# A change to a kernel

A Trainium2 kernel in Tile. Each change is traced through the code before it is run; then its result is given, and at the end why.

## The inputs

From the reference program:

~~~python
D_MODEL = 1024
BATCH = 1
SEQ = 1024
DEPTH = 1
MIX_WIDTH = D_MODEL
SB_HEADS = 8
SB_HEAD_DIM = 64
SB_WIDTH = SB_HEADS * SB_HEAD_DIM
SB_SCALE = SB_HEAD_DIM ** -0.5
MLA_HEADS = 4
QK_NOPE = 128
QK_ROPE = 64
V_DIM = 128
Q_LORA = 256
KV_LORA = 128
MLA_WIDTH = MLA_HEADS * V_DIM
MLA_SCALE = (QK_NOPE + QK_ROPE) ** -0.5
ROPE_BASE = 10000.0
IN_COLS = 3 * SB_WIDTH + Q_LORA + KV_LORA + QK_ROPE
D_FF = 4 * D_MODEL
BLOCK_Q = 128
NORM_EPS = 1e-6
_first_inputs = first_inputs
_narrow_inputs = first_inputs
DEPTH_2 = 2
BLOCK = 128
HEAD_DIM = 64
N_HEADS_FOX = 16
N_HEADS_DIL = 16
WIDTH_FOX = N_HEADS_FOX * HEAD_DIM
WIDTH_DIL = N_HEADS_DIL * HEAD_DIM
DIL_PATTERNS = ((128, 1), (512, 4), (2048, 16))
N_HEADS_RET = 4
RET_QK_DIM = 256
RET_V_DIM = 512
RET_CHUNK = 128
ROT_BASE = 10000.0
EPS = 1e-6
NEG = -1e30
N_EVEN = (DEPTH_2 + 1) // 2
N_ODD = DEPTH_2 // 2
EVEN_IN = 4 * WIDTH_FOX + N_HEADS_FOX + 4 * WIDTH_DIL
EVEN_MIX = WIDTH_FOX + WIDTH_DIL
f32 = jnp.float32
def setup_inputs(seed=0):
    out = dict(first_inputs(seed))
    for name, value in second_inputs(seed + 1).items():
        if name != "x":
            out[name + "_2"] = value
    return out
def setup_inputs(seed=0):
    import zlib
    import numpy as np
    out = dict(_drawn_inputs(seed))
    spreads = {}
    factors = {'even_norm_2': 8.0, 'even_b_f_2': 3.947, 'odd_norm_2': 64.0, 'final_norm_2': 7.38}
    for name, (base, spread) in spreads.items():
        noise = np.random.default_rng([zlib.crc32(name.encode()), seed]).standard_normal(out[name].shape)
        drawn = base * np.exp(spread * noise) if base else spread * noise
        out[name] = __import__('jax').numpy.asarray(drawn.astype(out[name].dtype))
    for name, factor in factors.items():
        out[name] = (out[name] * factor).astype(out[name].dtype)
    return out
~~~

## The kernel

This version passes the check below. Parts that the changes do not touch are left out, as marked.

~~~python
import itertools
from contextlib import ExitStack
import numpy as np
import concourse.bass as bass
import concourse.tile as tile
from concourse import mybir
F32 = mybir.dt.float32
F32R = mybir.dt.float32r
I32 = mybir.dt.int32
AF = mybir.ActivationFunctionType
ALU = mybir.AluOpType
PSUM = bass.MemoryType.PSUM
DRAM = bass.MemoryType.DRAM
P = 128
S = 1024
D = 1024
KD = D // P
NQ = S // P
HALF = 512
EPS = 1e-6
NEG = -1e30
MAGIC = 12582912.0
MLA_SCALE = 192.0 ** -0.5
def _pieces(w):
    return [(0, w)] if w <= HALF else [(0, w // 2), (w // 2, w // 2)]
CFG = dict(a_ps=(2,2,2,2), c_ps=(2,3,2,1), c_spread="ddsssttodd", seq1='s0 a0 q1 s1 q2 v1 w0 s2 c0 c1 c2 c3 q3', seq2='p s3 m0', seq3='m1 g2 m2 g3 m3', sb_abs=(0, 1, 2, 3, 4, 5, 6, 7), whi='act', oy='l', a_w=6, b_w=9, c_w=6, d_w=7, o_w=6, a_sq='vp', a_spread='ddsstttdd', vfirst=0, hp=2000, hpe=2000, c_pp=0, c_pt=3, c_vp=9, c_hp=2, a_pp=0, a_pt=2, a_st=2, a_sp=2, a_hp=2, a_f=1, a_hl=1, c_st=2, c_sp=2, d_sp=2, d_stp=1, d_sa=1, d_kt=1, w=7, c_y=('uh7','ul7'), a_R=1, a_ang='angle', a_msq='', d_late=1, d_fin=((0,4),(4,6),(6,8)), d_sc="vvvvvvpp", d_out="ddssttoo", d_at=0, d_order3=(2,3,0,1),d_il=0, d_first=0, d_order=(2,3,0,1), d_ps=(2,2,2,2))
def _run(*steps):
    steps = list(steps)
    while steps:
        for s in list(steps):
            if next(s, steps) is steps:
                steps.remove(s)
class _Tags:
    def __init__(self, pool, rest=None, **tags):
        self.pool, self.rest, self.tags = pool, rest, {k: itertools.cycle(v) for k, v in tags.items()}
    def tile(self, shape, dt, tag, name):
        if tag in self.tags:
            return self.pool.tile(shape, dt, tag=next(self.tags[tag]), name=name)
        return self.rest.tile(shape, dt, tag=tag, name=name)
class _Net:
    def __init__(self, tc, ins, out):
        self.tc, self.nc, self.i, self.out = tc, tc.nc, ins, out
        self.n = 0
        self.banks = []
        self.whi = "act"
    def name(self, s):
        self.n += 1
        return f"{s}_{self.n}"
    def pool(self, ctx, bufs=1, **k):
        return ctx.enter_context(self.tc.tile_pool(name=self.name("pool"), bufs=bufs, reuse_waits="tile", **k))
    def t(self, pool, tag, shape=(P, S), dt=F32, name=None):
        return pool.tile(list(shape), dt, tag=tag, name=self.name(name or tag))
    def load(self, out, in_):
        self.nc.sync.dma_start(out=out, in_=in_)
    def psum(self, ctx, d, s=0, t=0, o=0):
        mk = lambda n: self.pool(ctx, n, space=PSUM) if n else None
        self.dps, self.sps, self.tps, self.ops = mk(d), mk(s), mk(t), mk(o)
        self.banks = []
    def spread(self, names):
        self.banks = [{"s": self.sps, "t": self.tps, "o": self.ops, "d": self.dps}[c] for c in names]
    def bank(self):
        pool = self.banks.pop(0) if self.banks else self.dps
        return self.t(pool, "b", (P, HALF), name="dense")
    def weights(self, ctx, n=6):
        self.wp = self.pool(ctx, n)
    def weight(self, src, nk, m, hi_eng=None, lo_eng="pool"):
        st = self.t(self.wp, "w", (P, nk * m), name="wst")
        self.load(st, src)
        hi, lo = [self.t(self.wp, "w", (P, nk * m), F32R, name=n) for n in ("whi", "wlo")]
        self.split(hi, lo, st, hi_eng or self.whi, lo_eng)
        return [x.rearrange("p (k m) -> p k m", k=nk) for x in (hi, lo)]
    def split(self, hi, lo, src, hi_eng="act", lo_eng="dve"):
        nc = self.nc
        if hi_eng == "act":
            nc.scalar.activation(out=hi, in_=src, func=AF.Copy)
        else:
            nc.vector.tensor_copy(out=hi, in_=src)
        if lo_eng == "pool":
            nc.gpsimd.tensor_tensor(out=lo, in0=src, in1=hi.bitcast(F32), op=ALU.subtract)
        else:
            nc.vector.tensor_tensor(out=lo, in0=src, in1=hi.bitcast(F32), op=ALU.subtract)
    def padd(self, out, a, b, op=ALU.add):
        self.nc.gpsimd.tensor_tensor(out=out, in0=a, in1=b, op=op)
    def add(self, eng, out, a, b, op=ALU.add):
        (self.nc.vector if eng == "v" else self.nc.gpsimd).tensor_tensor(out=out, in0=a, in1=b, op=op)
    def flip(self, out, src):
        self.nc.tensor.transpose(out, src, self.ident)
    def mm3(self, ps, ah, al, bh, bl):
        nc, n = self.nc, len(ah)
        for k in range(n):
            nc.tensor.matmul(out=ps, lhsT=ah[k], rhs=bh[k], start=k == 0, stop=False)
            nc.tensor.matmul(out=ps, lhsT=ah[k], rhs=bl[k], start=False, stop=False)
            nc.tensor.matmul(out=ps, lhsT=al[k], rhs=bh[k], start=False, stop=k == n - 1)
    def project(self, src, u, evac, m=P, halves=range(2), **kw):
        uh, ul = u
        nk = len(uh)
        wh, wl = src if isinstance(src, list) else self.weight(src, nk, m, **kw)
        for h in halves:
            ps = self.bank()
            sl = slice(h * HALF, (h + 1) * HALF)
            self.mm3(ps[:m], [wh[:, k, :] for k in range(nk)], [wl[:, k, :] for k in range(nk)],
                     [uh[k][:, sl] for k in range(nk)], [ul[k][:, sl] for k in range(nk)])
            with self.tc.high_priority(offset=CFG['hpe']):
                evac(ps[:m], sl)
    def weight_t(self, src, nk, ncol, **kw):
        kk, w = min(nk, 1024 // ncol), []
        for k0 in range(0, nk, kk):
            wh, wl = self.weight(src[:, k0 * ncol:(k0 + kk) * ncol], kk, ncol, **kw)
            w += [(wh[:, k, :], wl[:, k, :]) for k in range(kk)]
        return w
    def project_t(self, *a, **kw):
        _run(self.project_t_steps(*a, **kw))
    def project_t_steps(self, src, u, evac, ncol=256, **kw):
        uh, ul = u
        nk = len(uh)
        w = src if isinstance(src, list) else self.weight_t(src, nk, ncol, **kw)
        per = HALF // ncol
        for t0 in range(0, NQ, per):
            bank = self.bank()
            for t in range(t0, t0 + per):
                ps = bank[:, (t - t0) * ncol:(t - t0 + 1) * ncol]
                ts = slice(t * P, (t + 1) * P)
                self.mm3(ps, [a[:, ts] for a in uh], [a[:, ts] for a in ul], [a for a, _ in w], [b for _, b in w])
            with self.tc.high_priority(offset=CFG['hpe']):
                for t in range(t0, t0 + per):
                    evac(t, bank[:, (t - t0) * ncol:(t - t0 + 1) * ncol])
            yield
    def values(self, src, u, rcol, dst, dv=64, **kw):
        nc = self.nc
        def evac(t, ps):
            pv = ps.rearrange("p (h d) -> p h d", d=dv)
            hi, lo = dst(t)
            if rcol is None:
                nc.scalar.activation(out=hi, in_=pv, func=AF.Copy)
                nc.vector.tensor_tensor(out=lo, in0=pv, in1=hi.bitcast(F32), op=ALU.subtract)
            else:
                r = rcol[:, t:t + 1]
                nc.scalar.activation(out=hi, in_=pv, func=AF.Copy, scale=r)
                nc.vector.scalar_tensor_tensor(out=lo, in0=pv, scalar=r, in1=hi.bitcast(F32),
                                               op0=ALU.mult, op1=ALU.subtract)
        self.project_t(src, u, evac, **kw)
    def scaled_split(self, src, g, uh, ul):
        nc = self.nc
        nc.scalar.activation(out=uh, in_=src, func=AF.Copy, scale=g)
        nc.vector.scalar_tensor_tensor(out=ul, in0=src, scalar=g, in1=uh.bitcast(F32),
                                       op0=ALU.mult, op1=ALU.subtract)
    def sumsq(self, src, acc, first, tmp, g=1.0, engs="pp"):
        nc = self.nc
        if first:
            nc.scalar.activation(out=acc, in_=src, func=AF.Square, scale=g)
        else:
            for h in range(2):
                sl = slice(h * HALF, (h + 1) * HALF)
                sq = self.t(tmp, "sq", (P, HALF))
                nc.scalar.activation(out=sq, in_=src[:, sl], func=AF.Square, scale=g)
                self.add(engs[h], acc[:, sl], acc[:, sl], sq)
    def rstd(self, out, x, n, t0, t1):
        nc = self.nc
        nc.vector.tensor_scalar(out=t0, in0=x, scalar1=1.0 / n, scalar2=EPS, op0=ALU.mult, op1=ALU.add)
        nc.scalar.activation(out=t1, in_=t0, func=AF.Ln)
        nc.scalar.activation(out=out, in_=t1, func=AF.Exp, scale=-0.5)
        nc.vector.tensor_tensor(out=t1, in0=out, in1=out, op=ALU.mult)
        nc.vector.tensor_tensor(out=t1, in0=t1, in1=t0, op=ALU.mult)
        nc.vector.tensor_scalar(out=t1, in0=t1, scalar1=-0.5, scalar2=1.5, op0=ALU.mult, op1=ALU.add)
        nc.vector.tensor_tensor(out=out, in0=out, in1=t1, op=ALU.mult)
    def rstd_col(self, accs, n, r, ts=range(NQ), scale=None):
        ps = self.bank()
        for t in ts:
            for j, a in enumerate(accs):
                self.nc.tensor.matmul(out=ps[:, t:t + 1], lhsT=a[:, t * P:(t + 1) * P], rhs=self.ones,
                                      start=j == 0, stop=j == len(accs) - 1)
        sl = slice(ts[0], ts[-1] + 1)
        x = ps[:, sl]
        if scale is not None:
            y = self.t(self.cols, "rc2", (P, NQ))[:, sl]
            self.nc.vector.tensor_tensor(out=y, in0=scale[:, sl], in1=scale[:, sl], op=ALU.mult)
            self.nc.vector.tensor_tensor(out=y, in0=x, in1=y, op=ALU.mult)
            x = y
        self.rstd(r[:, sl], x, n, self.t(self.cols, "rc0", (P, NQ))[:, sl], self.t(self.cols, "rc1", (P, NQ))[:, sl])
    def rows(self, r, R, ts=range(NQ)):
        for t0 in range(ts[0], ts[-1] + 1, 4):
            ps, n = self.bank(), min(4, ts[-1] + 1 - t0)
            for t in range(n):
                self.nc.tensor.matmul(out=ps[:, t * P:(t + 1) * P], lhsT=r[:, t0 + t:t0 + t + 1].to_broadcast([P, P]),
                                      rhs=self.ident, start=True, stop=True)
            self.nc.scalar.activation(out=R[:, t0 * P:(t0 + n) * P], in_=ps[:, 0:n * P], func=AF.Copy)
    def stack(self, dst, a, b, sl=slice(0, S)):
        self.load(dst[0:64, sl].bitcast(F32), a)
        self.load(dst[64:128, sl].bitcast(F32), b)
    def scores(self, qb, terms):
        w = S - qb * P
        for off, pw in _pieces(w):
            ps = self.t(self.sps, "b", (P, HALF), name="score")
            for j, (q, k) in enumerate(terms):
                self.nc.tensor.matmul(out=ps[:, 0:pw], lhsT=q[:, qb * P:(qb + 1) * P],
                                      rhs=k[:, qb * P + off:qb * P + off + pw],
                                      start=j == 0, stop=j == len(terms) - 1)
            yield off, pw, ps[:, 0:pw]
    def prob(self, qb):
        if self.ptag:
            return self.t(self.pp, f"p{qb}", (P, S - qb * P), name="p")
        return self.t(self.pp, "p")
# ... lines 203 to 208 left out
        for j, (off, pw, ps) in enumerate(self.scores(qb, terms)):
# ... lines 210 to 220 left out
    def sticks(self, qb, terms, mask):
# ... lines 222 to 225 left out
        for off, pw, ps in self.scores(qb, terms):
# ... lines 227 to 238 left out
        return z
    def mix(self, qp, ps, vterms):
        nc = self.nc
        o = self.t(self.ops, "b", (P, HALF), name="mixed")[:, 0:2 * P]
# ... lines 243 to 269 left out
    def head64(self, terms, mask, probs, vt, hv, od, a):
        nc = self.nc
        for qp in range(NQ // 2):
            ps = [probs(2 * qp + i, terms, mask) for i in range(2)]
            vterms = lambda kb: [(vt[kb][:, hv].rearrange("p a d -> p (a d)"), x) for x in "hl"]
            o = self.mix(qp, ps, vterms)
            d = od[64 * a:64 * a + 64, 2 * qp * P:(2 * qp + 2) * P]
            nc.scalar.activation(out=d, in_=o[0:64], func=AF.Copy)
            nc.vector.tensor_tensor(out=d, in0=d, in1=o[64:128], op=ALU.add)
            yield
    def consts(self, ctx):
        nc, tc, I = self.nc, self.tc, self.i
# ... lines 282 to 298 left out
        dr = ctx.enter_context(tc.tile_pool(name="dram", bufs=1, space=DRAM))
        d = lambda n, s=(P, S): dr.tile(list(s), F32, name=n)
        self.o_dr = [d(f"o_dr{j}") for j in range(8)]
        self.x_dr = [d(f"x_dr{j}") for j in range(8)]
        self.y_dr = [d(f"y_dr{j}") for j in range(16)]
# ... lines 304 to 311 left out
    def rope_angles(self, ak, dst):
        nc, I = self.nc, self.i
        a, k = ak[:, 0:HALF], ak[:, HALF:S]
        for h in range(2):
# ... lines 316 to 320 left out
            for j, shift in ((5, 0.0), (4, 0.25)):
# ... lines 322 to 332 left out
                self.load(self.c_dr[j][:, sl], dst)
    def u_tiles(self, pool, n=KD):
        return ([self.t(pool, f"uh{j}", dt=F32R) for j in range(n)], [self.t(pool, f"ul{j}", dt=F32R) for j in range(n)])
    def first_mix(self, life, hstack):
        nc, tc, I = self.nc, self.tc, self.i
        acc_sb, acc_m = [self.t(self.pool(hstack, side="right"), n) for n in ("acc_sb", "acc_m")]
        with ExitStack() as c1:
# ... lines 340 to 349 left out
            self.zp, hp, vp, tmp = rp(), rp(CFG['a_hp']), rp(8), rp()
            new_vt = lambda: [self.t(vp, "v", (P, 4, 2, 64), F32R) for _ in range(NQ)]
            with ExitStack() as c2:
                u = self.u_tiles(self.pool(c2))
                acc = [acc_sb, acc_m]
                xs = []
                for k in range(KD):
                    x = self.t(hp, ("q1", "q2", "k1", "k1")[k // 2]) if k < 6 else self.t(self.pp, f"p{k - 6}")
                    xs.append(x)
                w = self.weight_t(I["w_vs"][0], KD, 256, hi_eng="dve") if CFG["vfirst"] else I["w_vs"][0]
                wqk = None if CFG["vfirst"] else [self.weight(I[n][0], KD, P, hi_eng="dve") for n in ("w_qs", "w_ks")]
                for k in range(KD):
                    self.load(xs[k], I["xT"][k])
                for k in range(KD):
                    self.scaled_split(xs[k], self.g["attn"][k], u[0][k], u[1][k])
                for k in range(KD):
                    self.sumsq(xs[k], acc[k % 2], k < 2, _Tags(self.pp, sq=("p2", "p3")), engs=CFG["a_sq"])
                self.load(mask, I["smask"])
                self.spread("ooo" + CFG["a_spread"])
                self.rstd_col(acc, D, r1)
                self.rows(r1, R1)
                vt = new_vt()
                if CFG["vfirst"]:
                    self.values(w, u, r1, lambda t: (vt[t][:, :, 0, :], vt[t][:, :, 1, :]))
                self.sb_qk(0, u, R1, tmp, wqk)
                if not CFG["vfirst"]:
                    self.values(w, u, r1, lambda t: (vt[t][:, :, 0, :], vt[t][:, :, 1, :]))
                def todo(what, i):
                    nonlocal vt
# ... lines 379 to 390 left out
                    elif what == "a":
                        self.rope_angles(acc_m, self.t(tmp, CFG["a_ang"], (P, HALF)))
                for x in CFG["seq1"].split():
                    todo(x[0], int(x[1]))
            m = None
            for x in CFG["seq2"].split():
                if x[0] == "b":
                    _run(self.sb_pair(int(x[1]), hp, vt, mask, tmp, acc_sb), self.mla_head(int(x[2]), m, acc_m))
                elif x[0] == "s":
                    _run(self.sb_pair(int(x[1]), hp, vt, mask, tmp, acc_sb))
                elif x == "p":
                    m = self.mla_prep(c1)
                else:
                    _run(self.mla_head(int(x[1]), m, acc_m))
            r_sb, r_m = [self.t(self.cols, n, (P, NQ)) for n in ("r_sb", "r_m")]
            self.rstd_col([acc_sb], 512, r_sb)
            self.rows(r_sb, acc_sb)
            sb.close()
            h = self.residual(hstack)
            with ExitStack() as c2:
                yp, ytmp = self.pool(c2, 4, side="right"), _Tags(row, self.pool(c2, side="right"), y=("R1", "smask"))
                g = self.out_group(0, I["w_o"], self.o_dr, h, yp, ytmp, gain=self.g["mix"], scale=acc_sb,
                                   init=lambda m: self.load(h[m], I["xT"][m]))
                for x in CFG["seq3"].split():
                    if x == "p":
                        m = self.mla_prep(c1)
                    elif x[0] == "g":
                        _run(itertools.islice(g, int(x[1])))
                    else:
                        _run(self.mla_head(int(x[1]), m, acc_m))
                _run(g)
            self.rstd_col([acc_m], 512, r_m)
            self.rows(r_m, acc_m)
        self.next_pools(life)
        self.whi = "act"
        self.open_norm()
        self.out_proj(range(1, 2), I["w_o"], self.o_dr, h, lambda m: self.next_norm(h, m, "mlp"), self.g["mix"], acc_m, ups=[None], side="left" if CFG["oy"] == "l" else "right")
        return h
    def residual(self, hstack):
        p = self.pool(hstack, side="right")
        return [self.t(p, f"h{j}") for j in range(KD)]
    def next_pools(self, life):
        self.life = life
        self.rows_pool = self.pool(life)
        self.weights(life, CFG["w"])
        self.next_u()
    def next_u(self):
        self.up0 = getattr(self, "up", None)
        self.up = self.pool(self.life)
    def open_norm(self):
        self.nas = ExitStack()
        self.na = self.pool(self.nas, side="right")
        self.nsq = self.pool(self.nas, 2, side="right")
    def next_norm(self, h, k, g, extra=None):
        nc = self.nc
        if k == 0:
            self.un, self.R, self.r = self.u_tiles(self.up), self.t(self.rows_pool, "R"), self.t(self.rows_pool, "r", (P, NQ))
            self.acc = self.t(self.na, "acc0")
            if extra:
                self.acc2 = self.t(self.na, "acc1")
        self.scaled_split(h[k], self.g[g][k], self.un[0][k], self.un[1][k])
        for i in range(2):
            sl = slice(i * HALF, (i + 1) * HALF)
            sq = self.t(self.nsq, "sq", (P, HALF)) if k else self.acc[:, sl]
            nc.scalar.activation(out=sq, in_=h[k][:, sl], func=AF.Square)
            if extra and k:
                nc.vector.scalar_tensor_tensor(out=self.acc2[:, sl], in0=sq, scalar=self.g[extra][k], in1=self.acc2[:, sl],
                                               op0=ALU.mult, op1=ALU.add)
            elif extra:
                nc.vector.tensor_scalar(out=self.acc2[:, sl], in0=sq, scalar1=self.g[extra][k], scalar2=None, op0=ALU.mult)
            if k:
                self.add("p" if extra else "vp"[i], self.acc[:, sl], self.acc[:, sl], sq)
    def sb_qk(self, pr, u, R, tmp, ws=None):
        nc, I = self.nc, self.i
        for w, isq in zip(ws or (I["w_qs"][pr], I["w_ks"][pr]), (True, False)):
            def evac(ps, sl, isq=isq):
                f = self.t(tmp, "f", (P, HALF))
                hl = self.t(tmp, "hl", (P, 2, HALF), F32R)
                if isq:
                    nc.vector.scalar_tensor_tensor(out=f, in0=ps, scalar=0.125, in1=R[:, sl], op0=ALU.mult, op1=ALU.mult)
                else:
                    nc.vector.tensor_tensor(out=f, in0=ps, in1=R[:, sl], op=ALU.mult)
                self.split(hl[:, 0, :], hl[:, 1, :], f, "act", "pool")
                self.load(self.qk_dr[pr][0 if isq else 1][:, :, sl], hl.bitcast(F32))
            self.project(w, u, evac)
    def sb_pair(self, pr, hp, vt, mask, tmp, acc):
        od = self.t(tmp, "od")
        qd, kd = self.qk_dr[pr]
        for a in range(2):
            q1, q2, k1 = [self.t(hp, n, dt=F32R) for n in ("q1", "q2", "k1")]
            rows = slice(64 * a, 64 * a + 64)
            self.stack(k1, kd[rows, 0, :], kd[rows, 1, :])
            self.stack(q1, qd[rows, 0, :], qd[rows, 0, :])
            self.stack(q2, qd[rows, 1, :], qd[rows, 1, :])
            yield from self.head64([(q1, k1), (q2, k1)], mask, self.sticks, vt, (2 * pr + a) % 4, od, a)
        self.sumsq(od, acc, pr == 0, tmp)
        self.load(self.o_dr[pr], od)
    def values_out(self, src, u, r1, tmp):
        hold = {}
        def dst(t):
            hold[0] = self.t(tmp, "hl", (P, 4, 2, 64), F32R)
            return hold[0][:, :, 0, :], hold[0][:, :, 1, :]
        nc = self.nc
        def evac(t, ps):
            pv = ps.rearrange("p (h d) -> p h d", d=64)
            hi, lo = dst(t)
            nc.scalar.activation(out=hi, in_=pv, func=AF.Copy, scale=r1[:, t:t + 1])
            nc.vector.scalar_tensor_tensor(out=lo, in0=pv, scalar=r1[:, t:t + 1], in1=hi.bitcast(F32),
                                           op0=ALU.mult, op1=ALU.subtract)
            self.load(self.v_dr[t], hold[0].rearrange("p a b c -> p (a b c)").bitcast(F32))
        self.project_t(src, u, evac)
    def mla_c(self, j, u, R1, tmp):
        nc = self.nc
        def evac(ps, sl):
            f = self.t(tmp, "f", (P, HALF))
            nc.vector.tensor_tensor(out=f, in0=ps, in1=R1[:, sl], op=ALU.mult)
            self.load(self.c_dr[j][:, sl], f)
        self.project(self.i["w_c"][j], u, evac)
    def mla_prep(self, ctx):
        nc, I = self.nc, self.i
# ... lines 511 to 515 left out
        with ExitStack() as c2:
            tmp = self.pool(c2)
            for names, gs, (hi, lo), n, scale in (((0, 1), self.g["q_a"], q, 256, MLA_SCALE), ((2,), self.g["kv_a"], c, 128, 1.0)):
                cf = [self.t(tmp, f"cf{j}") for j in names]
                R = self.t(tmp, f"R{n if CFG["a_R"] else 0}")
# ... lines 521 to 524 left out
                self.rstd_col([R], n, rc)
                if scale != 1.0:
                    nc.vector.tensor_scalar(out=rc, in0=rc, scalar1=scale, scalar2=None, op0=ALU.mult)
                self.rows(rc, R)
                for j, f in enumerate(cf):
# ... lines 530 to 532 left out
            C, N = cs[:, 0, :], cs[:, 1, :]
            self.load(C, self.c_dr[4])
            self.load(N, self.c_dr[5])
            last = nc.scalar.activation(out=cs, in_=cs, func=AF.Sin)
            with self.tc.issue_after(last.ins):
                nc.scalar.preload_act_table_set("natural_log_exp_and_others")
            f = self.t(tmp, "cf2")
# ... lines 540 to 551 left out
            for j in range(2):
                def evac(ps, sl, j=j):
                    nc.scalar.activation(out=xf[j][:, sl], in_=ps, func=AF.Copy)
                self.project(I["w_qb"][4 + j], q, evac)
            for h in range(2):
                sl = slice(h * HALF, (h + 1) * HALF)
                for j in range(2):
# ... lines 559 to 562 left out
                    self.padd(a, a, b, ALU.add if j else ALU.subtract)
                    self.split(hl[:, 0, :], hl[:, 1, :], a, "act", "pool")
                    for k in range(2):
                        self.load(self.rq_dr[2 * j + k][:, sl], hl[:, k, :].bitcast(F32))
        return dict(q=q, c=c, rope_k=rope_k, mask=mask, hp=self.pool(ctx), vp=self.pool(ctx), tmp=None if CFG["a_msq"] else self.pool(ctx))
    def mla_head(self, hd, m, acc_m):
        nc, I = self.nc, self.i
        hp, vp = m["hp"], m["vp"]
        qn, kn, qr = [[self.t(hp, n + str(j), dt=F32R) for j in range(2)] for n in ("qn", "kn", "qr")]
        for j in range(2):
            for part in range(2):
                for r in range(2):
                    self.load(qr[j][r * 64 + 32 * part:r * 64 + 32 * part + 32].bitcast(F32),
                              self.rq_dr[2 * part + j][32 * hd:32 * hd + 32])
        for dst, w, uu in ((qn, I["w_qb"][hd], m["q"]), (kn, I["w_kb"][hd], m["c"])):
            self.project(w, uu, lambda ps, sl, dst=dst: self.split(dst[0][:, sl], dst[1][:, sl], ps))
        vt = [self.t(vp, f"v{t}", (P, 2, P), F32R) for t in range(NQ)]
        self.values(I["w_vb"][hd], m["c"], None, lambda t: (vt[t][:, 0:1, :], vt[t][:, 1:2, :]), P, ncol=P)
        terms = [(qn[0], kn[0]), (qn[0], kn[1]), (qn[1], kn[0]), (qr[0], m["rope_k"]), (qr[1], m["rope_k"])]
        od = self.t(vp, "odm")
        for qp in range(NQ // 2):
            ps = [self.softmax(2 * qp + i, terms, m["mask"]) for i in range(2)]
            o = self.mix(qp, ps, lambda kb: [(vt[kb][:, 0, :], "h"), (vt[kb][:, 0, :], "l"), (vt[kb][:, 1, :], "h")])
            nc.scalar.activation(out=od[:, 2 * qp * P:(2 * qp + 2) * P], in_=o, func=AF.Copy)
            yield
        self.sumsq(od, acc_m, hd == 0, _Tags(self.pp, sq=(CFG["a_msq"],)) if CFG["a_msq"] else m["tmp"], engs="vp")
        self.load(self.o_dr[4 + hd], od)
    def out_group(self, gr, w, y_dr, hs, yp, tmp, after=None, gain=None, scale=None, init=None):
        nc = self.nc
        yh, yl = [], []
        for k in range(4 * gr, 4 * gr + 4):
            y = self.t(tmp, "y")
            self.load(y, y_dr[k])
            a, b = self.t(yp, "yh", dt=F32R), self.t(yp, "yl", dt=F32R)
            if gain:
                self.scaled_split(y, gain[k], a, b)
            else:
                self.split(a, b, y)
            yh.append(a)
            yl.append(b)
        for m in range(KD):
            g = init(m) if init else None
            def evac(ps, sl, m=m, g=g):
                if g is not None:
                    nc.vector.scalar_tensor_tensor(out=hs[m][:, sl], in0=hs[m][:, sl], scalar=g, in1=ps,
                                                   op0=ALU.mult, op1=ALU.add)
                elif scale is not None:
                    t = self.t(tmp, "ys", (P, HALF))
                    nc.vector.tensor_tensor(out=t, in0=ps, in1=scale[:, sl], op=ALU.mult)
                    self.add("v" if sl.start else "p", hs[m][:, sl], hs[m][:, sl], t)
                else:
                    nc.vector.tensor_tensor(out=hs[m][:, sl], in0=ps, in1=hs[m][:, sl], op=ALU.add)
            self.project(w[gr, m], (yh, yl), evac)
            if after:
                after(m)
            yield
    def out_proj(self, groups, w, y_dr, hs, after, gain=None, scale=None, ups=(), side="right", stage=None):
        with ExitStack() as ctx:
            self.psum(ctx, 8)
            tmp, yp = stage or self.pool(ctx, 2), None if all(ups) else self.pool(ctx, 4, side=side)
            for gr, up in zip(groups, itertools.cycle(ups)):
                _run(self.out_group(gr, w, y_dr, hs, self.next_y(up) if up else yp, tmp,
                                    after if gr == groups[-1] else None, gain, scale))
    def mlp(self, hs):
        nc, tc, I = self.nc, self.tc, self.i
        u, R = self.un, self.R
        with ExitStack() as ctx:
            self.psum(ctx, 8)
            tmp, hp = self.pool(ctx, 2), self.pool(ctx, 5)
            self.rstd_col([self.acc], D, self.r)
            self.rows(self.r, R)
            for b in range(8):
                hid = [], []
                for j in range(4):
                    a, l = self.t(hp, "hh", dt=F32R), self.t(hp, "hl", dt=F32R)
                    def evac(ps, sl, a=a, l=l):
                        t = self.t(tmp, "mt", (P, HALF))
                        nc.vector.scalar_tensor_tensor(out=t, in0=ps, scalar=0.0, in1=R[:, sl], op0=ALU.max, op1=ALU.mult)
                        nc.scalar.activation(out=t, in_=t, func=AF.Square)
                        self.split(a[:, sl], l[:, sl], t, "act", "pool")
                    self.project(I["w_up"][4 * b + j], u, evac, hi_eng="dve")
                    hid[0].append(a)
                    hid[1].append(l)
                for m in range(KD):
                    def evac(ps, sl, m=m):
                        nc.vector.tensor_tensor(out=hs[m][:, sl], in0=ps, in1=hs[m][:, sl], op=ALU.add)
                    self.project(I["w_dn"][b, m], hid, evac, hi_eng="dve")
                    if b == 7:
                        self.load(self.x_dr[m], hs[m])
                        self.next_norm(hs, m, "fe", "final^2")
    def even_scale(self, R1):
        r1 = self.t(self.cols, "r1", (P, NQ))
        self.rstd_col([self.acc], D, r1)
        self.rstd_col([self.acc2], D, self.r, scale=r1)
        self.nc.vector.tensor_tensor(out=self.r, in0=self.r, in1=r1, op=ALU.mult)
        self.rows(self.r, self.R)
        self.rows(r1, R1)
        self.load(self.r_dr, R1)
    def even(self, hstack):
        nc, tc, I = self.nc, self.tc, self.i
        with ExitStack() as ctx:
            self.psum(ctx, *CFG["c_ps"])
            u, R, r = self.un, self.R, self.r
            row = self.pool(ctx)
            mask = self.t(row, "mask")
            w_fa = self.weight(I["w_fa"][0], KD, 16)
            self.spread(CFG["c_spread"])
            self.even_scale(mask)
            self.nas.close()
            hstack.close()
            mask = self.t(row, "mask")
            self.load(mask, I["cmask"])
            vp = self.pool(ctx, CFG['c_vp'])
            with tc.tile_pool(name=self.name("fr"), bufs=1, reuse_waits="tile") as fp:
                self.forget_rows(w_fa, u, R, fp)
            self.ptag = CFG['c_pp'] == 0
            self.pp, self.ptp = self.pool(ctx, CFG['c_pp'] or 1), self.pool(ctx, CFG['c_pt'])
            hp, tmp, odp = self.pool(ctx, CFG['c_hp']), self.pool(ctx), self.pool(ctx, 2)
            vts, stage = {}, {}
            def dense(p):
                f, pr = "fd"[p // 8], p % 8
                stage[p] = []
                for w, isq in ((I["w_q" + f][pr], True), (I["w_k" + f][pr], False)):
                    x = self.t(tmp, "qf" if isq else "kf")
                    def evac(ps, sl, isq=isq, x=x):
                        if isq:
                            nc.vector.scalar_tensor_tensor(out=x[:, sl], in0=ps, scalar=0.125, in1=R[:, sl],
                                                           op0=ALU.mult, op1=ALU.mult)
                        else:
                            nc.vector.tensor_tensor(out=x[:, sl], in0=ps, in1=R[:, sl], op=ALU.mult)
                    self.project(w, u, evac)
                    stage[p].append(x)
                if p % 2 == 0:
                    vt = vts[p // 2] = [self.t(vp, "v", (P, 4, 2, 64), F32R) for _ in range(NQ)]
                    self.values(I["w_v" + f][pr // 2], u, r, lambda t: (vt[t][:, :, 0, :], vt[t][:, :, 1, :]))
            def gate(p, od):
                g = self.t(tmp, "gate")
                def evac(ps, sl):
                    s = self.t(tmp, "sg", (P, HALF))
                    nc.vector.tensor_tensor(out=g[:, sl], in0=ps, in1=R[:, sl], op=ALU.mult)
                    self.sigmoid(s, g[:, sl])
                    self.padd(g[:, sl], g[:, sl], s, ALU.mult)
                self.project(I["w_g" + "fd"[p // 8]][p % 8], u, evac)
                self.padd(od, od, g, ALU.mult)
                self.load(self.y_dr[p], od)
            def attend(p, mask):
                fox, pr = p < 8, p % 8
                q1, q2, k1 = [[self.t(hp, n, dt=F32R) for _ in range(2)] for n in ("q1", "q2", "k1")]
                k2 = [self.t(hp, "k2", dt=F32R) for _ in range(2)] if fox else None
                for x, isq in zip(stage.pop(p), (True, False)):
                    for h in range(2):
                        sl = slice(h * HALF, (h + 1) * HALF)
                        hl = self.t(tmp, "hl", (P, 2, HALF), F32R)
                        self.split(hl[:, 0, :], hl[:, 1, :], x[:, sl], "act", "pool")
                        for a in range(2):
                            rows = slice(64 * a, 64 * a + 64)
# ... lines 719 to 738 left out
            for p in range(16):
# ... lines 740 to 745 left out
                gate(p, od)
            hs, yp = self.next_res(self.up)
            R1 = self.t(odp, "od")
            self.load(R1, self.r_dr)
            def init(m):
                self.load(hs[m], self.x_dr[m])
                self.add("p", hs[m], hs[m], R1, ALU.mult)
                return self.g["final"][m]
            _run(self.out_group(0, I["w_eo"], self.y_dr, hs, yp, _Tags(tmp, y=("qf", "kf")), init=init))
        return hs
    def next_res(self, up):
        return [self.t(up, f"u{p}{j}") for p in "hl" for j in range(4, 8)], self.next_y(up)
    def next_y(self, up, j=0):
        return _Tags(up, yh=[f"uh{j + k}" for k in range(4)], yl=[f"ul{j + k}" for k in range(4)])
    def sigmoid(self, out, x):
        nc = self.nc
        nc.scalar.activation(out=out, in_=x, func=AF.Abs)
        nc.scalar.activation(out=out, in_=out, func=AF.Exp, scale=-1.0)
        nc.scalar.activation(out=out, in_=out, func=AF.Ln, bias=1.0)
        nc.vector.scalar_tensor_tensor(out=out, in0=x, scalar=0.0, in1=out, op0=ALU.min, op1=ALU.subtract)
        nc.scalar.activation(out=out, in_=out, func=AF.Exp)
    def forget_rows(self, w, u, R, fp):
        nc, I = self.nc, self.i
        n = 16
        x, e, c, one = self.t(fp, "fx", (n, S)), self.t(fp, "fe", (n, S)), self.t(fp, "fc", (n, S + 1)), self.t(fp, "f1", (n, S), F32R)
        ch, cl, nh, nl = [self.t(fp, f, (n, S), F32R) for f in ("fch", "fcl", "fnh", "fnl")]
        def evac(ps, sl):
            nc.vector.tensor_tensor(out=x[:, sl], in0=ps, in1=R[0:n, sl], op=ALU.mult)
        self.project(w, u, evac, m=n)
        nc.vector.tensor_scalar(out=x, in0=x, scalar1=self.g["b_f"][0][0:n], scalar2=-1.0, op0=ALU.add, op1=ALU.mult)
        nc.scalar.activation(out=e, in_=x, func=AF.Abs)
        nc.scalar.activation(out=e, in_=e, func=AF.Exp, scale=-1.0)
        nc.scalar.activation(out=e, in_=e, func=AF.Ln, bias=1.0)
        nc.vector.tensor_scalar(out=x, in0=x, scalar1=0.0, scalar2=None, op0=ALU.max)
        nc.vector.memset(c[:, 0:1], 0.0)
        nc.vector.tensor_tensor_scan(out=c[:, 1:S + 1], data0=x, data1=e, initial=0.0, op0=ALU.add, op1=ALU.add)
        nc.vector.tensor_scalar(out=one, in0=x, scalar1=0.0, scalar2=1.0, op0=ALU.mult, op1=ALU.add)
        self.split(ch, cl, c[:, 0:S])
        nc.vector.tensor_scalar(out=nh, in0=ch.bitcast(F32), scalar1=-1.0, scalar2=None, op0=ALU.mult)
        nc.vector.tensor_scalar(out=nl, in0=cl.bitcast(F32), scalar1=-1.0, scalar2=None, op0=ALU.mult)
        for dst, rows in ((self.xq_dr, (one, one, ch, cl)), (self.xk_dr, (nh, nl, one, one))):
            for j, src in enumerate(rows):
                self.load(dst.rearrange("(h r) s -> h r s", r=4)[:, j, :], src.bitcast(F32))
    def odd(self, hstack):
        nc, tc, I = self.nc, self.tc, self.i
        with ExitStack() as ctx:
            self.psum(ctx, *CFG["d_ps"])
            u, R, r = self.un, self.R, self.r
            self.spread("dddsstood")
            self.rstd_col([self.acc], D, r)
            self.rows(r, R)
            self.nas.close()
            hstack.close()
            row, tmp, stp, dgp, gp, self.bns = [self.pool(ctx, n) for n in (1, 1, CFG["d_stp"], 1, 2, 4)]
            ktp = self.pool(ctx, CFG["d_kt"])
            hp = self.up0
            C, N, m01 = self.t(row, "C"), self.t(row, "N"), self.t(row, "m01", (P, P))
            ident = self.t(row, "ident_r", (P, P), F32R)
            nc.vector.tensor_copy(out=ident, in_=self.ident)
            self.load(C, I["rcos"])
            self.load(N, I["rsin"])
            self.load(m01, I["m01"])
            def dense(hd):
                qk = []
                for s, (w, dec) in enumerate((("w_rq", "gq"), ("w_rk", "gk"))):
                    G = self.t(tmp, "G")
                    self.load(G, I[dec][hd:hd + 1, :].to_broadcast([P, S]))
                    nc.vector.tensor_tensor(out=G, in0=G, in1=R, op=ALU.mult)
                    x1 = self.t(tmp, "rx0")
                    t = [self.t(hp, f"uh{4 * s + j}", dt=F32R) for j in range(4)]
                    def evac(ps, sl):
                        nc.vector.tensor_tensor(out=x1[:, sl], in0=ps, in1=G[:, sl], op=ALU.mult)
                    self.project(I[w][hd, 0], u, evac)
                    def evac(ps, sl):
                        x2 = self.t(tmp, "rx1", (P, HALF))
                        nc.vector.tensor_tensor(out=x2, in0=ps, in1=G[:, sl], op=ALU.mult)
                        for j, (xa, xb) in enumerate(((x1[:, sl], x2), (x2, x1[:, sl]))):
                            a, b = self.t(tmp, "ra", (P, HALF)), self.t(tmp, "rb", (P, HALF))
                            nc.vector.tensor_tensor(out=a, in0=xa, in1=C[:, sl], op=ALU.mult)
                            self.padd(b, xb, N[:, sl], ALU.mult)
                            nc.vector.tensor_tensor(out=a, in0=a, in1=b, op=ALU.add if j else ALU.subtract)
                            self.split(t[2 * j][:, sl], t[2 * j + 1][:, sl], a, "act", "pool")
                    self.project(I[w][hd, 1], u, evac)
                    qk.append(t)
                vt = [self.t(hp, f"ul{t}", dt=F32R).rearrange("p (a b c) -> p a b c", a=2, b=2) for t in range(NQ)]
                for g in range(2):
                    self.values(I["w_rv"][hd, g], u, r, lambda t: (vt[t][:, 0, g:g + 1, :], vt[t][:, 1, g:g + 1, :]), 256)
                return qk[0], qk[1], vt
            def gate(hd):
                for g in range(2):
                    def evac(t, ps):
                        x, s = self.t(gp, "gx", (P, 256)), self.t(gp, "gs", (P, 256))
                        nc.vector.tensor_scalar(out=x, in0=ps, scalar1=r[:, t:t + 1], scalar2=None, op0=ALU.mult)
                        self.sigmoid(s, x)
                        self.padd(x, x, s, ALU.mult)
                        self.load(self.z_dr[hd][:, t, g * 256:(g + 1) * 256], x)
                    yield from self.project_t_steps(I["w_rg"][hd, g], u, evac)
            def state(c, k, vt, st):
                kt = []
# ... lines 845 to 857 left out
            def retain(hd, q, k, vt):
                late = []
                order = CFG["d_order"] if hd < 3 else CFG["d_order3"]
                for qp in order:
# ... lines 862 to 933 left out
    def group_norm(self, hd, qb, o, tmp):
        nc = self.nc
        st, mv = self.t(self.bns, "bst", (P, 6)), self.t(self.bns, "bmv", (P, 2))
        sc, t0, t1 = [self.t(self.bns, n, (P, 1)) for n in ("bsc", "bt0", "bt1")]
# ... lines 938 to 948 left out
        for c in range(4):
            self.load(self.y_dr[4 * hd + c][:, qb * P:(qb + 1) * P], yt[:, c, :])
    def final(self, hs, row, tmp):
        nc, w, up = self.nc, self.i["w_oo"], self.up0
        R, acc, r = self.t(row, "C"), self.t(row, "N"), self.t(self.cols, "r1", (P, NQ))
        yp = self.next_y(up)
# ... lines 955 to 969 left out
        for t0, t1 in CFG["d_fin"]:
# ... lines 971 to 988 left out
_GAINS = [("attn", 8), ("final", 8), ("even", 8), ("mlp", 8), ("odd", 8), ("final2", 8), ("mix", 8),
# ... lines 990 to 1010 left out
def _pack(w, m=P):
    w = np.asarray(w)
    k, e = w.shape
    return w.reshape(k // P, P, e // m, m).transpose(2, 1, 0, 3).reshape(e // m, P, k // P * m)
def _col(g):
    return np.asarray(g).reshape(-1, P).T
def _layout(x, positions, attn_norm_g, w_in, q_a_norm_g, w_q_b, kv_a_norm_g, w_kv_b, sb_out_norm_g,
# ... lines 1018 to 1026 left out
    g = [_col(attn_norm_g[0]), _col(final_norm_g), _col(even_norm_2[0]), _col(mlp_norm_g[0]), _col(odd_norm_2[0]),
         _col(final_norm_2), _col(sb_out_norm_g[0]), _col(mla_out_norm_g[0]), _col(q_a_norm_g[0]),
         _col(kv_a_norm_g[0]), np.tile(freq, 4)[:, None], bf]
# ... lines 1030 to 1059 left out
def build(tc, ins, out, phases="ABCD"):
    net = _Net(tc, ins, out)
    with ExitStack() as life, ExitStack() as hstack:
# ... lines 1063 to 1082 left out
        if "C" in phases:
# ... lines 1084 to 1086 left out
            net.open_norm()
            def after(m):
                net.load(net.h_dr[m], h[m])
                net.next_norm(h, m, "odd")
# ... lines 1091 to 1099 left out
def kernel(**inputs):
# ... lines 1101 to 1104 left out
    ins = {k: nc.dram_tensor(f"in_{k}_dram", v.shape, mybir.dt.from_np(v.dtype), kind="ExternalInput").ap()
           for k, v in arrays.items()}
    out = nc.dram_tensor("out_0_dram", (KD, P, S), F32, kind="ExternalOutput").ap()
# ... lines 1108 to 1113 left out
~~~

## The check

Each version is built for the chip and then run in the instruction-level simulator with its race detector on. The run must end, and the outputs must be finite and agree with the reference within bounds. A version can fail by a data race, a semaphore race, a deadlock, NaN or inf, wrong values, a read of memory that it has not written, or a refusal by the build. The simulator fills memory that was never written with NaN and refuses most reads of bytes that still belong to an earlier tile. Tile gives a tile its slot at its first write; tiles of one tag take their slots in the order in which the code first writes them, while other ready work may be reordered; a deadlock over slots is found when the kernel is built.

## Change 1, to the kernel above

~~~diff
--- before.py
+++ after.py
@@ -43,6 +43,7 @@
         self.n = 0
         self.banks = []
         self.whi = "act"
+        self.started = None
     def name(self, s):
         self.n += 1
         return f"{s}_{self.n}"
@@ -91,7 +92,7 @@
             nc.tensor.matmul(out=ps, lhsT=ah[k], rhs=bh[k], start=k == 0, stop=False)
             nc.tensor.matmul(out=ps, lhsT=ah[k], rhs=bl[k], start=False, stop=False)
             nc.tensor.matmul(out=ps, lhsT=al[k], rhs=bh[k], start=False, stop=k == n - 1)
-    def project(self, src, u, evac, m=P, halves=range(2), **kw):
+    def products(self, src, u, m=P, halves=range(2), **kw):
         uh, ul = u
         nk = len(uh)
         wh, wl = src if isinstance(src, list) else self.weight(src, nk, m, **kw)
@@ -100,8 +101,13 @@
             sl = slice(h * HALF, (h + 1) * HALF)
             self.mm3(ps[:m], [wh[:, k, :] for k in range(nk)], [wl[:, k, :] for k in range(nk)],
                      [uh[k][:, sl] for k in range(nk)], [ul[k][:, sl] for k in range(nk)])
-            with self.tc.high_priority(offset=CFG['hpe']):
-                evac(ps[:m], sl)
+            yield ps[:m], sl
+    def project(self, src, u, evac, **kw):
+        started, self.started = self.started, None
+        for ps, sl in started or self.products(src, u, **kw):
+            evac(ps, sl)
+    def start(self, *a, **kw):
+        self.started = list(self.products(*a, **kw))
     def weight_t(self, src, nk, ncol, **kw):
         kk, w = min(nk, 1024 // ncol), []
         for k0 in range(0, nk, kk):
@@ -121,9 +127,8 @@
                 ps = bank[:, (t - t0) * ncol:(t - t0 + 1) * ncol]
                 ts = slice(t * P, (t + 1) * P)
                 self.mm3(ps, [a[:, ts] for a in uh], [a[:, ts] for a in ul], [a for a, _ in w], [b for _, b in w])
-            with self.tc.high_priority(offset=CFG['hpe']):
-                for t in range(t0, t0 + per):
-                    evac(t, bank[:, (t - t0) * ncol:(t - t0 + 1) * ncol])
+            for t in range(t0, t0 + per):
+                evac(t, bank[:, (t - t0) * ncol:(t - t0 + 1) * ncol])
             yield
     def values(self, src, u, rcol, dst, dv=64, **kw):
         nc = self.nc
@@ -419,12 +424,13 @@
                     else:
                         _run(self.mla_head(int(x[1]), m, acc_m))
                 _run(g)
+        self.next_pools(life)
+        self.whi = "act"
+        def late():
             self.rstd_col([acc_m], 512, r_m)
             self.rows(r_m, acc_m)
-        self.next_pools(life)
-        self.whi = "act"
         self.open_norm()
-        self.out_proj(range(1, 2), I["w_o"], self.o_dr, h, lambda m: self.next_norm(h, m, "mlp"), self.g["mix"], acc_m, ups=[None], side="left" if CFG["oy"] == "l" else "right")
+        self.out_proj(range(1, 2), I["w_o"], self.o_dr, h, lambda m: self.next_norm(h, m, "mlp"), self.g["mix"], acc_m, ups=[None], late=late, side="left" if CFG["oy"] == "l" else "right")
         return h
     def residual(self, hstack):
         p = self.pool(hstack, side="right")
@@ -587,7 +593,7 @@
             yield
         self.sumsq(od, acc_m, hd == 0, _Tags(self.pp, sq=(CFG["a_msq"],)) if CFG["a_msq"] else m["tmp"], engs="vp")
         self.load(self.o_dr[4 + hd], od)
-    def out_group(self, gr, w, y_dr, hs, yp, tmp, after=None, gain=None, scale=None, init=None):
+    def out_group(self, gr, w, y_dr, hs, yp, tmp, after=None, gain=None, scale=None, init=None, late=None):
         nc = self.nc
         yh, yl = [], []
         for k in range(4 * gr, 4 * gr + 4):
@@ -600,6 +606,9 @@
                 self.split(a, b, y)
             yh.append(a)
             yl.append(b)
+        if late:
+            self.start(w[gr, 0], (yh, yl))
+            late()
         for m in range(KD):
             g = init(m) if init else None
             def evac(ps, sl, m=m, g=g):
@@ -616,19 +625,20 @@
             if after:
                 after(m)
             yield
-    def out_proj(self, groups, w, y_dr, hs, after, gain=None, scale=None, ups=(), side="right", stage=None):
+    def out_proj(self, groups, w, y_dr, hs, after, gain=None, scale=None, ups=(), side="right", stage=None, late=None):
         with ExitStack() as ctx:
             self.psum(ctx, 8)
             tmp, yp = stage or self.pool(ctx, 2), None if all(ups) else self.pool(ctx, 4, side=side)
             for gr, up in zip(groups, itertools.cycle(ups)):
                 _run(self.out_group(gr, w, y_dr, hs, self.next_y(up) if up else yp, tmp,
-                                    after if gr == groups[-1] else None, gain, scale))
+                                    after if gr == groups[-1] else None, gain, scale, late=late))
     def mlp(self, hs):
         nc, tc, I = self.nc, self.tc, self.i
         u, R = self.un, self.R
         with ExitStack() as ctx:
             self.psum(ctx, 8)
             tmp, hp = self.pool(ctx, 2), self.pool(ctx, 5)
+            self.start(I["w_up"][0], u, hi_eng="dve")
             self.rstd_col([self.acc], D, self.r)
             self.rows(self.r, R)
             for b in range(8):
@@ -665,8 +675,8 @@
             u, R, r = self.un, self.R, self.r
             row = self.pool(ctx)
             mask = self.t(row, "mask")
-            w_fa = self.weight(I["w_fa"][0], KD, 16)
             self.spread(CFG["c_spread"])
+            self.start(I["w_fa"][0], u, m=16)
             self.even_scale(mask)
             self.nas.close()
             hstack.close()
@@ -674,7 +684,7 @@
             self.load(mask, I["cmask"])
             vp = self.pool(ctx, CFG['c_vp'])
             with tc.tile_pool(name=self.name("fr"), bufs=1, reuse_waits="tile") as fp:
-                self.forget_rows(w_fa, u, R, fp)
+                self.forget_rows(I["w_fa"][0], u, R, fp)
             self.ptag = CFG['c_pp'] == 0
             self.pp, self.ptp = self.pool(ctx, CFG['c_pp'] or 1), self.pool(ctx, CFG['c_pt'])
             hp, tmp, odp = self.pool(ctx, CFG['c_hp']), self.pool(ctx), self.pool(ctx, 2)
@@ -791,7 +801,8 @@
         with ExitStack() as ctx:
             self.psum(ctx, *CFG["d_ps"])
             u, R, r = self.un, self.R, self.r
-            self.spread("dddsstood")
+            self.spread("ddssttood")
+            self.start(I["w_rq"][0, 0], u)
             self.rstd_col([self.acc], D, r)
             self.rows(r, R)
             self.nas.close()
~~~

### Trace

1. Hunks in order.
 - `__init__` gains `self.started = None`.
 - `project` splits into a generator `products` (weights, banks, `mm3`, then yield), a consumer `project`, and `start`, which runs the generator to its end and keeps the `(ps, sl)` list. The `high_priority` wrapper around evac goes.
 - `project_t_steps` loses its `high_priority` wrapper.
 - `first_mix`: `rstd_col([acc_m], 512, r_m)` and `rows(r_m, acc_m)` move out of `c1` into `late`.
 - `out_group` and `out_proj` take `late`; `start(w[gr, 0], (yh, yl))` precedes it.
 - `mlp`: `start(I["w_up"][0], u, hi_eng="dve")` before `rstd_col`.
 - `even`: `start(I["w_fa"][0], u, m=16)` after `spread`; `forget_rows` receives the raw source.
 - `odd`: spread becomes `"ddssttood"`, and `start(I["w_rq"][0, 0], u)` precedes `rstd_col`.

2. `project` without a start. `started, self.started = self.started, None` gives None, so `self.products(src, u, **kw)` is iterated lazily: half 0 `mm3`, evac, half 1 `mm3`, evac, which is the old order. `m=n`, `hi_eng` and list sources all pass through. With a start, `products` has already issued both halves. The list holds two tuples, so it is truthy, and the slices are (0,512) and (512,1024). In traced order both `mm3` groups now precede both evacs.

3. Could a started list be consumed by the wrong `project`? It goes to the next call.
 - `out_group`: after `late()`, which calls only `rstd_col` and `rows`, the loop reaches m=0 and `self.project(w[gr, m], (yh, yl), evac)`. Only this group passes `late`, with gr=1, so `w[1, 0]` matches. At m=1 `started` is None. The interleaved group 0 in `first_mix` passes no `late` and is exhausted by `_run(g)`.
 - `mlp`: the next call is b=0, j=0, `I["w_up"][0]`, with the same `hi_eng`.
 - `even`: `even_scale` contains no project, so the next call is the one in `forget_rows`, with m=16 on both sides.
 - `odd`: the next call printed is in `dense(hd)`, s=0, `I["w_rq"][hd, 0]`. The calling lines are left out. Nothing printed before `dense` projects, and `gate` uses `project_t_steps`, which ignores `started`. Whether hd=0 is first is not printed; no printed line contradicts it.

4. Banks in `out_proj` and `mlp`: `self.psum(ctx, 8)` clears `banks`, so every bank is from dps, eight slots. Start holds 2, `rstd_col` takes 1, `rows` takes 2 (t0 = 0, 4). That is 5 of 8 before the first evac, so nothing needed to produce the scale waits for a held bank. The remaining m trips rotate through released slots.

5. Banks in `even`: `c_ps=(2,3,2,1)`, list `ddsssttodd`. Start takes d,d, filling dps. The two `rstd_col` calls take s,s. `rows(self.r, self.R)` takes s,t; `rows(r1, R1)` takes t,o. This uses three s, two t and one o, exactly the pool sizes. The started evac reads `R[0:n]`, which needs only the s and t banks already obtained. The remaining d,d serve the next project, traced after both forget evacs that release them. Does this make a cycle? The first need of a held d bank comes after its release, and the release depends on nothing later. It closes.

6. Banks in `odd`: `d_ps=(2,2,2,2)`. Start takes d,d; `rstd_col` takes s; `rows` takes s,t. Then `dense` evacuates the d banks with `G`, which is loaded and multiplied by R first. The following project takes t,o; the next two entries are o,d. The old list would have given `rstd_col` the third d behind two held ones, and evac would then have waited on it; the new third letter is s, so that cycle is absent.

7. `G` and `x1` are in `tmp`, opened after `self.nas.close()` and `hstack.close()`. Could their space wait for something behind the held banks? Their predecessors include the `yh` and `yl` tiles of the `out_proj` before, whose readers are traced before `odd`. None needs the d banks. In `even`, `fp` is likewise opened after the closes, and its predecessors have readers traced earlier.

8. `acc_m` outside `c1`. The tile comes from `hstack`, opened before `c1`, side right, and is still the `scale` of `out_proj`, so its lifetime does not grow. `late` reads all of it as lhsT in `rstd_col`, then `rows` overwrites it with ScalarE copies; Tile records that write after read. The m=0 evac `in1=scale[:, sl]` is traced after `late()`, so it reads the broadcast row and not the sum of squares. `r_m` comes from `self.cols`, as do `rc0` and `rc1`; the creation of that pool is left out, but `mlp` uses it after `first_mix` through `rstd_col`, so it outlives `c1`.

9. PSUM after `c1`: the old banks go with `c1`, and `late` runs inside `out_proj`, after `self.psum(ctx, 8)` has replaced `dps`. No stale pool is reached.

10. Weight slots. Each start takes three tiles of tag `w` in a pool of 7 (`CFG["w"]`): `wst`, `whi`, `wlo`. The matmuls finish with them before any evac and need no scale, so the slots release while the banks are held. In `out_group` the y tiles are split before `start`, so `yh` and `yl` are written before the matmuls read them.

11. Accumulation groups: each started half has its own bank, `start` true at k=0 only, and `rstd_col` has another bank. The Trainium skill says a first matmul clears the written bits of its whole bank and quadrants; no two open groups share a bank here, so no partial sum is lost. With m=16, `ps[:16]` is both written and read.

12. Removed `high_priority`: it carries no semaphore and no data edge. Tile still derives waits from accesses; only ready-order changes. In traced order, each bank's evac precedes the reuse of its slot.

13. Engines: evac operands are unchanged. No new GpSimd operand lies in PSUM; `scale[:, sl]`, R and G are in SBUF, so each evac has one PSUM input.

14. Weighing. The riskiest new access is evac on banks held across the norm computation, notably `odd`; `"ddssttood"` closes it by giving `rstd_col` and `rows` banks outside the full d pool. The residue is the unseen first `dense` call, which would give wrong values if it were not head 0. The forecast is a pass.

Verdict before the run: it passes the check (chance of passing: 87 in 100).

### Result

The version passed the check.

## Why change 1 passed

A near version deadlocked:

~~~text
DeadlockException: Deadlock detected!
Tile uh4_6784_33975 (needed by I-34038, InstDMACopy from kernel.py::55) is waiting for a slot of tag 'uh4' of pool 'pool_5700' (bufs=1); all of that tag's slots are held by uh4_5830_26666.
Tile ul4_6788_33979 (needed by I-34364, InstDMACopy from kernel.py::55) is waiting for a slot of tag 'ul4' of pool 'pool_5700' (bufs=1); all of that tag's slots are held by ul4_5838_26674.
Tile uh5_6785_33976 (needed by I-34102, InstDMACopy from kernel.py::55) is waiting for a slot of tag 'uh5' of pool 'pool_5700' (bufs=1); all of that tag's slots are held by uh5_5831_26667.
[cut]
~~~

From that version to this one:

~~~diff
--- before.py
+++ after.py
@@ -802,5 +802,5 @@
             self.psum(ctx, *CFG["d_ps"])
             u, R, r = self.un, self.R, self.r
-            self.spread("dddsstood")
+            self.spread("ddssttood")
             self.start(I["w_rq"][0, 0], u)
             self.rstd_col([self.acc], D, r)
~~~

The easiest place to break is `odd`. `self.start(I["w_rq"][0, 0], u)` fills both halves before any evac, so it holds both slots of the two-slot d pool (`d_ps=(2,2,2,2)`). Those slots are freed only by an evac that multiplies by `G`, and `G` is multiplied by `R`, which needs `rstd_col` and `rows`.

With "dddsstood", `rstd_col` draws the third d. It waits for a held bank, whose release waits for `rstd_col`: a cycle. With "ddssttood" it draws s, and `rows` draws s and t, so R is produced while both d banks stay held. The rule comes from the code plus the message: a slot is not reused until its tile's last reader has run.

The near message does not name the banks in its uncut part. Its waiters uh4_6784, uh5_6785 and ul4_6788 are numbered as `next_res` creates tiles, and the holders uh4_5830 and ul4_5838 as `u_tiles` does. Likely the holders are odd's u, whose later projections never ran, and the waiters are later residual loads. The unchanged list was safe in the passing kernel because no started banks were held there. `even` draws only s, t and o for its scales while its two d are held, and the `psum(ctx, 8)` phases that start a projection draw 5 of 8 before the first evac.

On a chip. No chip run of this version is shown, and a pass in the simulator leaves that open.

The trace in hindsight. The forecast was right. Step 6 decided it, and named the cycle of the near version before its message was shown; its draws recount as d,d, then s, then s,t, then t,o. Step 10 is false in "The matmuls finish with them before any evac": half 0's evac needs only half 0's products and its scale, so nothing makes half 1's matmuls finish before it. The slots are still released, since those matmuls need no scale. Step 3 assumed that the first unseen `dense` call is head 0; the pass settles that the started products reached the right consumer within the check's bounds. Step 9 rested on left-out lines for where the earlier PSUM pools were opened.

To carry over. When projections are started before the scale that their evacuation needs, count the banks they hold per pool, and check that every bank drawn to compute that scale comes from a pool with a free slot.
